# A change to a kernel

A Trainium2 kernel in raw Bass. Each change is traced through the code before it is run; then its result is given, and at the end why.

## The inputs

From the reference program:

~~~python
D_MODEL = 1024
BATCH = 1
SEQ = 512
DEPTH = 2
DEC_BATCH = 1
DEC_SEQ = 256
PAST_LEN = 128
GRID_W = 64
NORM_EPS = 1e-6
GLA_HEADS = 4
GLA_DK = 64
GLA_DV = 128
GLA_RANK = 16
GLA_GATE_NORM = 16.0
GLA_CHUNK = 64
FNET_GROUPS = 4
FNET_GW = 128
ATTN_HEADS = 8
KV_HEADS = 2
HEAD_DIM = 128
ROPE_THETA = 10000.0
Q_BLOCK = 128
FFN_HIDDEN = -(-8 * D_MODEL // (3 * 256)) * 256
AB_IN = 2 * GLA_HEADS * GLA_DK + 2 * GLA_HEADS * GLA_DV + 2 * GLA_RANK + FNET_GROUPS * FNET_GW
AB_OUT = GLA_HEADS * GLA_DV + FNET_GROUPS * FNET_GW
C_IN = (ATTN_HEADS + 2 * KV_HEADS) * HEAD_DIM
kernel_name = 'hybrid_gla_fnet_axial_gqa_encoder'
_drawn_inputs = setup_inputs
def setup_inputs(seed: int = 0) -> dict:
    key = jax.random.key(seed)
    ks = jax.random.split(key, 24)
    ne = (DEPTH + 1) // 2
    no = DEPTH // 2
    f32 = jnp.float32
    def nrm(k, shape, scale):
        return jax.random.normal(k, shape, f32) * scale
    def gain(k, shape):
        return 1.0 + 0.01 * jax.random.normal(k, shape, f32)
    return {
        'x_prompt': nrm(ks[0], (BATCH, SEQ, D_MODEL), 1.0),
        'x_sample': nrm(ks[1], (DEC_BATCH, DEC_SEQ, D_MODEL), 1.0),
        'ab_norm': gain(ks[2], (ne, D_MODEL)),
        'ab_w_in': nrm(ks[3], (ne, D_MODEL, AB_IN), D_MODEL ** -0.5),
        'gla_up_f': nrm(ks[4], (ne, GLA_RANK, GLA_HEADS * GLA_DK), GLA_RANK ** -0.5),
        'gla_bias_f': nrm(ks[5], (ne, GLA_HEADS * GLA_DK), 0.1),
        'gla_up_b': nrm(ks[6], (ne, GLA_RANK, GLA_HEADS * GLA_DK), GLA_RANK ** -0.5),
        'gla_bias_b': nrm(ks[7], (ne, GLA_HEADS * GLA_DK), 0.1),
        'gla_out_norm': gain(ks[8], (ne, GLA_DV)),
        'ab_w_out': nrm(ks[9], (ne, AB_OUT, D_MODEL), AB_OUT ** -0.5),
        'c_norm': gain(ks[10], (no, D_MODEL)),
        'c_w_in': nrm(ks[11], (no, D_MODEL, C_IN), D_MODEL ** -0.5),
        'c_q_norm': gain(ks[12], (no, HEAD_DIM)),
        'c_k_norm': gain(ks[13], (no, HEAD_DIM)),
        'c_w_out': nrm(ks[14], (no, ATTN_HEADS * HEAD_DIM, D_MODEL), (ATTN_HEADS * HEAD_DIM) ** -0.5),
        'ffn_norm': gain(ks[15], (DEPTH, D_MODEL)),
        'ffn_w_gate': nrm(ks[16], (DEPTH, D_MODEL, FFN_HIDDEN), D_MODEL ** -0.5),
        'ffn_w_up': nrm(ks[17], (DEPTH, D_MODEL, FFN_HIDDEN), D_MODEL ** -0.5),
        'ffn_w_down': nrm(ks[18], (DEPTH, FFN_HIDDEN, D_MODEL), FFN_HIDDEN ** -0.5),
    }
def setup_inputs(seed=0):
    import zlib
    import numpy as np
    out = dict(_drawn_inputs(seed))
    spreads = {}
    factors = {'ab_norm': 5.455,
     'gla_bias_f': 4.393,
     'gla_bias_b': 4.549,
     'gla_out_norm': 8.0,
     'c_norm': 8.0,
     'c_q_norm': 23.482,
     'c_k_norm': 8.0,
     'ffn_norm': 5.987}
    for name, (base, spread) in spreads.items():
        noise = np.random.default_rng([zlib.crc32(name.encode()), seed]).standard_normal(out[name].shape)
        drawn = base * np.exp(spread * noise) if base else spread * noise
        out[name] = __import__('jax').numpy.asarray(drawn.astype(out[name].dtype))
    for name, factor in factors.items():
        out[name] = (out[name] * factor).astype(out[name].dtype)
    return out
~~~

## The kernel

This version passes the check below. Parts that the changes do not touch are left out, as marked.

~~~python
from contextlib import ExitStack
import itertools
import numpy as np
import concourse.bass as bass
import concourse.mybir as mybir
from concourse.alu_op_type import AluOpType as ALU
ACT = mybir.ActivationFunctionType
F32 = mybir.dt.float32
F32R = mybir.dt.float32r
AX = mybir.AxisListType
P = 128
D = 1024
KT = D // P
SEQ, DEC = 512, 256
TOK = SEQ + DEC
# ... lines 16 to 19 left out
HEADS, DK, DV, RANK, CHUNK = 4, 64, 128, 16, 64
NCH = TOK // CHUNK
GATE_NORM = 16.0
FG, FW = 4, 128
# ... lines 24 to 30 left out
C_Q, C_K, C_V = 0, HEADS * DK, 2 * HEADS * DK
# ... lines 32 to 72 left out
    before = [_holds[(_half + j) % 4] for j in range(halves)]
# ... lines 74 to 171 left out
def trunk_kernel(nc, x_prompt, x_sample, ab_w_in, ab_w_out, c_w_in, c_w_out, w_gate, w_up, w_down,
                 columns, up_pad, tables, rope, dft, y_prompt, y_sample):
    ctx = ExitStack()
    with ctx:
# ... lines 176 to 183 left out
        A = fresh(2 * KT * KB3)
# ... lines 185 to 210 left out
        ident, mask = tab[:, 0, :], tab[:, 1:3, :]
# ... lines 212 to 226 left out
        qpad = at("qpad", [HEADS, TOK], A)
        kintok = at("kintok", [2, TT, P], A + 4 * KB3)
        state = at("state", [NCH, 2, P], A + 8 * KB3)
        kin = at("kin", [2, TOK], Dreg + 8 * KB3)
        probs_ab = T[0:3] + [at(f"masked{j}", [HEADS * P], A + 12 * KB3 + j * HEADS * P * 4) for j in range(3)]
# ... lines 232 to 250 left out
        unit_ps = ctx.enter_context(nc.psum_tensor("unit_ps", [P, 2, 2, 512], F32))
        misc_ps = ctx.enter_context(nc.psum_tensor("misc_ps", [P, 4, 512], F32))
        def ups(n):
            return unit_ps[:, n % 2, :, 0:HALF]
        banks = unit_ps[:, :, :, :].rearrange("p a b n -> p (a b) n")
# ... lines 256 to 259 left out
            s = HALF_AT[n]
            return wlo[:, s:s + 2, :, :].rearrange("p a k n -> p (a k) n")
        def x_bank(layer, q):
            return 2 * (FREE_SLOT[layer] ^ (q % 2))
        def c_bank(layer):
            return 2 * FREE_SLOT[layer] + 1
        def z_bank(layer):
            return 2 * (1 - FREE_SLOT[layer]) + 1
        def down_banks(layer, j):
            return unit_ps[:, FREE_SLOT[layer] ^ (j % 2), :, 0:HALF]
        ranks_ps = misc_ps[0:2 * RANK, 0:4:3, 0:HALF]
        def sums_ps(g):
            return misc_ps[:, 1, 0:2 * TT] if g == CHAIN["ab"] else misc_ps[:, 0, 0:2 * TT]
        def load_ps(f):
            return misc_ps[:, 1:3, 0:HALF] if f % LOAD_BANKS == 2 else unit_ps[:, f % LOAD_BANKS, :, 0:HALF]
        def two(ap):
            return ap.rearrange("p (a b) -> p a b", a=2)
        def sem(name):
            return ctx.enter_context(nc.semaphore(name))
        x_landed = [sem(f"x_landed{j}") for j in range(QUARTERS)]
        ident_landed, columns_landed, up_landed = sem("ident_landed"), sem("columns_landed"), sem("up_landed")
        rope_landed = sem("rope_landed")
        weights_landed = [sem(f"weights_landed{j}") for j in range(4)]
        hi_split, lo_split = sem("hi_split"), sem("lo_split")
        unit_done, unit_read = sem("unit_done"), sem("unit_read")
        h_hi, h_lo = sem("h_hi"), sem("h_lo")
        h_squared = sem("h_squared")
        sums_ready = sem("sums_ready")
        h_full, n_ready, hp_hi, hp_lo = sem("h_full"), sem("n_ready"), sem("hp_hi"), sem("hp_lo")
        p1_kept, u2_kept, p7_kept = sem("p1_kept"), sem("u2_kept"), sem("p7_kept")
        c11_sum, c21_sum, c22_sum, gate_scaled = sem("c11_sum"), sem("c21_sum"), sem("c22_sum"), sem("gate_scaled")
        y_scaled = sem("y_scaled")
        sq_ready, sq_summed, sum_zeroed = sem("sq_ready"), sem("sq_summed"), sem("sum_zeroed")
        colsum_done, root_done, inv_done = sem("colsum_done"), sem("root_done"), sem("inv_done")
        bc_done, bc_read = sem("bc_done"), sem("bc_read")
        const_ready, minus_ready = sem("const_ready"), sem("minus_ready")
        table_ready = sem("table_ready")
        x_half, last_half = sem("x_half"), sem("last_half")
        half_done, half_read = sem("half_done"), sem("half_read")
        reset_ready = sem("reset_ready")
        vT_done, vT_read = sem("vT_done"), sem("vT_read")
        z_done, z_read, log_ready, log_step = sem("z_done"), sem("z_read"), sem("log_ready"), sem("log_step")
        gate_ready, gate_summed = sem("gate_ready"), sem("gate_summed")
        r_silu = sem("r_silu")
        qpad_zeroed = sem("qpad_zeroed")
        exp_pos, exp_neg, decay_ready = sem("exp_pos"), sem("exp_neg"), sem("decay_ready")
        q_gated, k_gated = sem("q_gated"), sem("k_gated")
        kT_done, kT_read = sem("kT_done"), sem("kT_read")
        kv_done, kv_added, state_sum = sem("kv_done"), sem("kv_added"), sem("state_sum")
        att_done, att_masked = sem("att_done"), sem("att_masked")
        o_done, o_read = sem("o_done"), sem("o_read")
        osq_ready, o_gated = sem("osq_ready"), sem("o_gated")
        mixed_hi, mixed_lo = sem("mixed_hi"), sem("mixed_lo")
        folded, middle_zeroed = sem("folded"), sem("middle_zeroed")
        wave_done, wave_hi, wave_lo = sem("wave_done"), sem("wave_hi"), sem("wave_lo")
        y_done = sem("y_done")
        silu_done, prod_done, act_hi, act_lo = sem("silu_done"), sem("prod_done"), sem("act_hi"), sem("act_lo")
        qk_sq, turn_landed, turn_scaled, rope_gained = sem("qk_sq"), sem("turn_landed"), sem("turn_scaled"), sem("rope_gained")
        qk_cos, qk_sum, qk_hi, qk_lo = sem("qk_cos"), sem("qk_sum"), sem("qk_hi"), sem("qk_lo")
        s_done, s_max, s_neg, s_exp, s_inv, s_norm = (sem("s_done"), sem("s_max"), sem("s_neg"), sem("s_exp"),
                                                      sem("s_inv"), sem("s_norm"))
        pT_done, pT_read, pv_done, pv_hi, pv_lo = (sem("pT_done"), sem("pT_read"), sem("pv_done"), sem("pv_hi"),
                                                   sem("pv_lo"))
        input_passed = sem("input_passed")
        y_turned, y_first, y_second = sem("y_turned"), sem("y_first"), sem("y_second")
        y_stored = sem("y_stored")
        def flip_bank(j):
            return misc_ps[:, 2, :] if j % 2 == 0 else unit_ps[:, 1, 0, :]
        values_bank = unit_ps[:, 1, 1, :]
        def product_source(n):
# ... lines 330 to 335 stand in the diff
            if i < 2 * FG - 1:
                eng.wait_ge(wave_done, i + 1)
            else:
                eng.wait_ge(unit_done, BASE["fnet"] + 1)
        def wave_ps(i):
            tiles = len(FOLDED[i % 2])
            return misc_ps[:, i % 4, 0:tiles * FW].rearrange("p (m n) -> p m n", m=tiles)
        def sample_bank(g):
            return unit_ps[:, 0, g // 2, (g % 2) * DEC:(g % 2 + 1) * DEC]
        def token_product(eng, part, g):
            if part and g < 2:
                eng.wait_ge(y_done, FG - 1 + 2)
            elif not part and g < FG - 1:
                eng.wait_ge(y_done, g + 1)
            else:
                eng.wait_ge(unit_done, BASE["fnet"] + 3 + part)
        block = ctx.enter_context(nc.Block())
        @block.sync
        def _(sp):
            for part in range(QUARTERS):
                features = slice(part * D // QUARTERS, (part + 1) * D // QUARTERS)
                for tiles, source in ((slice(0, SEQ // P), x_prompt), (slice(SEQ // P, TT), x_sample)):
                    sp.dma_start(x_tok[:, tiles, features],
                                 source[:, features].rearrange("(m p) d -> p m d", p=P)).then_inc(x_landed[part], 16)
            turn = itertools.count()
            def free_slot():
                slot, end = LOADS[next(turn)]
                if end is not None:
                    sp.wait_ge(lo_split, end - KT + 1)
                return slot
            def weights(src, kt):
                slot = free_slot()
                sp.dma_start(raws[slot][:, 0:kt, :], src.rearrange("(k p) n -> p k n", p=P)).then_inc(
                    weights_landed[slot], 16)
            def turn_head(i):
                sp.wait_ge(unit_read, reads(BASE["c"] + UNIT_OF[i]))
                if i:
                    sp.wait_ge(qk_sum, i)
                for quarter in range(4):
                    to, of = quarter * HD // 4, (quarter ^ 1) * HD // 4
                    sp.dma_start(T[0][to:to + HD // 4, :], T[2 + i % 2][of:of + HD // 4, :]).then_inc(turn_landed, 16)
            assert free_slot() == RAW_AT[BASE["ab"]][0][0] == 0
            for n, (_, _, c) in enumerate(AB_UNITS[1:]):
                weights(ab_w_in[:, c:c + P], KT)
            for j in range(4):
                slot = free_slot()
                sp.dma_start(raws[slot], dft[j].rearrange("p (k n) -> p k n", k=KT)).then_inc(weights_landed[slot], 16)
            for j in range(KT):
                weights(ab_w_out[:, j * P:(j + 1) * P], KT)
            for layer in range(2):
                if layer:
                    for n, (kind, _, c) in enumerate(C_UNITS):
                        if n - TURN_LOADS in UNIT_OF:
                            turn_head(UNIT_OF.index(n - TURN_LOADS))
                        if kind == "o":
                            weights(c_w_out[0:EARLY_KT[c // P] * P, c:c + P], EARLY_KT[c // P])
                        else:
                            weights(c_w_in[:, c:c + P], KT)
                    for n in range(KT):
                        if len(C_UNITS) + n - TURN_LOADS in UNIT_OF:
                            turn_head(UNIT_OF.index(len(C_UNITS) + n - TURN_LOADS))
                        first = EARLY_KT[n] if n < EARLY_UNITS else 0
                        weights(c_w_out[first * P:, n * P:(n + 1) * P], KT - first)
                first = 0
                for c, tiles in enumerate(CHUNKS):
                    for i in range(tiles):
                        if c == 0 and i == 1:
                            sp.wait_ge(unit_done, BASE[f"gate_up{layer}0"])
                        for mat in (w_gate, w_up):
                            weights(mat[layer][:, (first + i) * P:(first + i + 1) * P], KT)
# ... lines 406 to 409 left out
            def store(rows, tiles, sl):
                sp.dma_start(rows.rearrange("(m p) d -> p m d", p=P), y_tok[:, tiles, sl]).then_inc(y_stored, 16)
            for n in range(KT):
                sl = slice(n * P, (n + 1) * P)
                sp.wait_ge(y_first, n + 1)
                if n == KT - 1:
                    store(y_prompt[0:HALF, sl], slice(0, HT), sl)
                sp.wait_ge(y_second, n + 1)
                if n < KT - 1:
                    store(y_prompt[:, sl], slice(0, SEQ // P), sl)
                else:
                    store(y_prompt[HALF:, sl], slice(HT, SEQ // P), sl)
                store(y_sample[:, sl], slice(SEQ // P, TT), sl)
            sp.wait_ge(y_stored, 16 * (2 * KT + 1))
        @block.tensor
        def _(pe):
# ... lines 426 to 429 left out
            def linear(n, slot, pair, kt, waits, middle=None, ready=None, passed=None):
# ... lines 431 to 434 left out
                for k in range(kt):
# ... lines 436 to 439 left out
                    for h in range(2):
                        last = product3(unit_ps[:, slot, h, 0:HALF], unit_hi(n)[:, k, :], unit_lo(n)[:, k, :],
# ... lines 442 to 446 left out
            def linear_halves(n, slot, pair, kt, waits):
# ... lines 448 to 450 left out
                for h in range(2):
                    for k in range(kt):
                        last = product3(unit_ps[:, slot, h, 0:HALF], unit_hi(n)[:, k, :], unit_lo(n)[:, k, :],
# ... lines 454 to 461 left out
            def broadcast(g):
# ... lines 463 to 467 left out
                for m in range(TT):
                    last = pe.matmul(misc_ps[:, 1 + m // HT, (m % HT) * P:(m % HT + 1) * P],
                                     inv[:, g % 2, m:m + 1].to_broadcast([P, P]), ident, start=True, stop=True)
# ... lines 471 to 491 left out
                for m in range(TT):
                    last = pe.transpose(load_ps(n)[:, m // HT, (m % HT) * P:(m % HT + 1) * P],
                                        x_tok[:, m, n * P:(n + 1) * P], ident)
                last.then_inc(unit_done, 1)
                if n >= 2:
                    gate_ranks(n - 2)
            def turn_keys(d, t):
                pe.wait_ge(k_gated, 2 * d + t + 1)
                if d == 0 and t == 0:
                    pe.wait_ge(vT_read, HEADS)
                elif d and t == 0:
                    pe.wait_ge(state_sum, NS)
                elif d:
                    pe.wait_ge(att_masked, TT)
                for m in range(TT):
                    last = pe.transpose(keys_banks(t)[:, m // HT, (m % HT) * P:(m % HT + 1) * P],
                                        kin[:, t, m * P:(m + 1) * P], ident)
                last.then_inc(kT_done, 1)
            for j, (kind, _, _) in enumerate(AB_UNITS):
                n = BASE["ab"] + j
                if j == 0:
                    for k in (KT - 2, KT - 1):
                        gate_ranks(k)
                elif j == 1:
                    linear(n, n % 2, pairA, KT, (h_lo, KT, reads(BASE["ab"] - 1)),
                           {2: lambda: trunk_sums(CHAIN["ab"], 0), 4: lambda: broadcast(CHAIN["ab"])})
                else:
                    linear(n, n % 2, pairA, KT, (h_lo, KT, reads(n - 2)),
                           passed=input_passed if j == len(AB_UNITS) - 1 else None)
                if AB_UNITS[j - 1][0] == "v":
                    k = AB_UNITS[j - 1][1]
                    pe.wait_ge(unit_read, reads(n - 1))
                    if k == 0:
                        pe.wait_ge(z_read, 4)
                    elif k >= 2:
                        pe.wait_ge(vT_read, k - 1)
                    for m in range(TT):
                        last = pe.transpose(misc_ps[:, 2 * (k % 2) + m // HT, (m % HT) * P:(m % HT + 1) * P],
                                            T[1 + k % 2][:, m * P:(m + 1) * P], ident)
                    last.then_inc(vT_done, 1)
                if j in (2, 3):
                    pe.wait_ge(unit_read, reads(BASE["ab"]))
                    pe.wait_ge(up_landed, 16)
                    pe.wait_ge(bc_read, 1)
                    for t in range(2):
                        dt = 2 * (j - 2) + t
                        if dt >= 2:
                            pe.wait_ge(z_read, dt - 1)
                        for h in range(2):
                            last = pe.matmul(misc_ps[:, 2 * t + h, 0:HALF], upw[0:2 * RANK, dt, :],
                                             ranks[0:2 * RANK, h * HALF:(h + 1) * HALF], start=True, stop=True)
                        last.then_inc(z_done, 1)
                if j == len(AB_UNITS) - 2:
                    for t in range(2):
                        turn_keys(0, t)
            def keys_values(d, i):
                c = STATES[d][i][0]
                rows = slice(c % 2 * CHUNK, (c % 2 + 1) * CHUNK)
                if i >= 2:
                    pe.wait_ge(state_sum, NS * d + i - 1)
                for t in range(2):
                    for e in range(2):
                        last = pe.matmul(misc_ps[e * DK:(e + 1) * DK, i % 2, t * P:(t + 1) * P],
                                         kintok[rows, t, c // 2, e * DK:(e + 1) * DK],
                                         v_ab[rows, c // 2, (2 * t + e) * DV:(2 * t + e + 1) * DV],
                                         start=True, stop=True)
                last.then_inc(kv_done, 1)
            def chunk_scores(d, r):
                m = ORDER[d][r][0]
                pe.wait_ge(q_gated, 2 * d + 2)
# ... lines 562 to 570 stand in the diff
                pe.wait_ge(osq_ready, r + 1)
                for h in range(HEADS):
                    at_column = 2 * (h * TT + m)
                    last = pe.matmul(unit_ps[:, 1, 0, at_column:at_column + 2], o_sq[:, r % 3, h, :], ones[:, :],
                                     start=True, stop=True)
                if r == TT - 1:
                    last.then_inc(colsum_done, HEADS)
            def tile_output(d, r):
                m, states = ORDER[d][r]
                pe.wait_ge(att_masked, TT * d + r + 1)
                pe.wait_ge(state_sum, NS * d + states)
                if d or r >= 2:
                    pe.wait_ge(o_read, TT * d + r - 1)
                else:
                    pe.wait_ge(unit_read, reads(BASE["fnet"] - 1))
                inter = [c for c in (2 * m, 2 * m + 1) if c not in FIRSTS[d]]
                for t in range(2):
                    for h in (2 * t, 2 * t + 1):
                        last = pe.matmul(unit_ps[:, 0, r % 2, h * P:(h + 1) * P], v_ab[:, m, h * DV:(h + 1) * DV],
                                         probs_ab[r][:, h * P:(h + 1) * P], start=h == 0, stop=h == HEADS - 1 and not inter)
                    for c in inter:
                        o = (c % 2) * CHUNK
                        out = unit_ps[:, 0, r % 2, :].rearrange("p (h i) -> p h i", h=HEADS)
                        last = pe.matmul(out[:, 2 * t:2 * t + 2, o:o + CHUNK], state[:, c, t, :],
                                         qpad[:, 2 * t:2 * t + 2, c * CHUNK:(c + 1) * CHUNK],
                                         start=False, stop=t == 1 and c == inter[-1])
                last.then_inc(o_done, 1)
                if d == 0 and r in (3, 4):
                    turn_keys(1, r - 3)
                if d and r >= 2:
                    head_column_sums(r - 2)
            for d in range(2):
                pe.wait_ge(kT_read, 2 * d + 2)
                for i in range(NS):
                    keys_values(d, i)
                    if 0 <= i - 2 < TT:
                        chunk_scores(d, i - 2)
                    if i >= 3 and i % 2:
                        tile_output(d, (i - 3) // 2)
                for r in (TT - 2, TT - 1):
                    tile_output(d, r)
            for r in (TT - 2, TT - 1):
                head_column_sums(r)
            def broadcast_head(h):
                pe.wait_ge(inv_done, CHAIN["o"] + HEADS)
                if h >= 2:
                    pe.wait_ge(bc_read, CHAIN["o"] + h - 1)
                else:
                    pe.wait_ge(o_read, 2 * TT)
                for m in range(TT):
                    last = pe.matmul(unit_ps[:, h % 2, m // HT, (m % HT) * P:(m % HT + 1) * P],
                                     inv_o[:, h * TT + m:h * TT + m + 1].to_broadcast([P, P]), ident,
                                     start=True, stop=True)
                last.then_inc(bc_done, 1)
            n = BASE["fnet"]
            for i in range(2 * FG):
                g, b, part = i // 2, i % 4, i % 2
                if i == 0:
                    pe.wait_ge(lo_split, n - KT + 1)
                    pe.wait_ge(folded, FOLDS * FG)
                    pe.wait_ge(att_masked, 2 * TT)
                    pe.wait_ge(state_sum, 2 * NS)
                if i >= 4:
                    pe.wait_ge(wave_lo, i - 3)
                for m in FOLDED[part]:
                    odd, at_column = SINES[m], (m - FOLDED[part][0]) * FW
                    middle_tile = m == FOLDED[part][len(FOLDED[part]) // 2]
                    last = pe.matmul(misc_ps[:, b, at_column:at_column + FW], f_ab[:, g, m * P:(m + 1) * P],
                                     turns[:, odd, :], start=True, stop=True)
                    if middle_tile:
                        last = pe.matmul(misc_ps[0:2, b, at_column:at_column + FW], middle[:, g, part, :],
# ... lines 642 to 646 left out
            for j in range(2):
                n = BASE["fnet"] + 1 + j
                pe.wait_ge(lo_split, n - KT + 1)
                for g in range(FG):
                    for kk in range(2):
                        k = 2 * j + kk
                        last = product3(misc_ps[:, g, :], wave[:, 0, g, k, :], wave[:, 1, g, k, :],
# ... lines 654 to 714 left out
            def turn_output(f, halves):
                for h in halves:
# ... lines 717 to 722 left out
                    for m in range(HT):
                        last = pe.transpose(misc_ps[:, 2 * (f % 2) + h, m * P:(m + 1) * P],
# ... lines 725 to 796 left out
            def head_sums(i):
# ... lines 798 to 800 left out
                for m in range(TT):
                    last = pe.matmul(misc_ps[:, bank, 2 * m:2 * m + 2], T[1][:, m * P:(m + 1) * P], ones[:, :],
                                     start=True, stop=True)
                last.then_inc(colsum_done, 1)
            def attention_scores(j):
# ... lines 806 to 809 left out
                q = slice(s0 + qt * P, s0 + (qt + 1) * P)
                kv = h // (AH // KVH)
                last = product3(misc_ps[:, j % 2, 0:ln], pairB[:, h, 0, q], pairB[:, h, 1, q],
# ... lines 813 to 834 left out
            def between(slot):
                for what, i in PLAN.get(slot, ()):
# ... lines 837 to 846 left out
                    elif what == "values_turn":
# ... lines 848 to 850 left out
                        for m in range(TT):
                            last = pe.transpose(unit_ps[:, 1, m // HT, (m % HT) * P:(m % HT + 1) * P],
# ... lines 853 to 855 left out
            for j, (kind, _, _) in enumerate(C_UNITS):
                n = BASE["c"] + j
                pe.wait_ge(lo_split, n - KT + 1)
                for slot in range(8):
# ... lines 860 to 866 left out
                    for k in range(kt * (slot % 4) // 4, kt * (slot % 4 + 1) // 4):
# ... lines 868 to 871 left out
                        tokens = slice(half * HALF, (half + 1) * HALF)
                        last = product3(unit_ps[:, 0, half, 0:HALF], unit_hi(n)[:, k, :], unit_lo(n)[:, k, :],
# ... lines 874 to 891 left out
        def _(act):
# ... lines 893 to 937 left out
            def decays(dt):
# ... lines 939 to 946 left out
                end = slice(CHUNK - 1, TOK, CHUNK) if d == 0 else slice(0, TOK, CHUNK)
# ... lines 948 to 962 left out
            for j, (kind, k, _) in enumerate(AB_UNITS):
# ... lines 964 to 966 left out
                if AB_UNITS[j - 1][0] == "v":
                    k_last = AB_UNITS[j - 1][1]
                    values_turned(k_last + 1, misc_ps[:, 2 * (k_last % 2):2 * (k_last % 2) + 2, 0:HALF],
# ... lines 970 to 991 left out
            for m in range(TT):
                act.wait_ge(o_done, m + 1)
                act.activation(o_ab[:, :, m * P:(m + 1) * P], unit_ps[:, 0, m % 2, :].rearrange("p (h i) -> p h i", h=HEADS),
# ... lines 995 to 1005 left out
            act.activation(root_o[:, :], unit_ps[:, 1, 0, 0:2 * HEADS * TT:2], ACT.Sqrt, scale=1.0 / DV,
# ... lines 1007 to 1016 left out
            for part, (s0, ln) in enumerate(((0, SEQ), (SEQ, DEC))):
                if part:
                    ahead(BASE["fnet"] + 3)
                for g in range(FG):
                    token_product(act, part, g)
                    act.activation(pairB[:, HEADS + g, 0, s0:s0 + ln], sample_bank(g) if part else misc_ps[:, g, :],
# ... lines 1023 to 1040 left out
            def project(seg, layer):
                full, sums, parts = H_FULL * layer, N_SUMS * layer, H_PARTS * layer
                first, second = slice(0, HALF), slice(HALF, TOK)
                for f in range(KT):
                    n = BASE[seg] + f
                    if f < HK:
# ... lines 1047 to 1049 left out
                        gained(layer, f, T[0], slice(0, TOK))
# ... lines 1051 to 1062 left out
                    gained(layer, f, tile, slice(0, TOK))
# ... lines 1064 to 1097 left out
            def second_copied(f):
                act.wait_ge(y_turned, 2 * f + 2)
                act.activation(y_tok[:, HT:, f * P:(f + 1) * P],
                               misc_ps[:, 2 * (f % 2) + 1, 0:HALF].rearrange("p (m e) -> p m e", m=HT),
# ... lines 1102 to 1150 left out
            def head_root(i):
# ... lines 1152 to 1154 left out
                if QK[i][1] == "q":
                    act.activation(root[:, g % 2, :], misc_ps[:, 3, 0:2 * TT:2], ACT.Sqrt,
                                   bias=cols[:, COL["eps_sum"]:COL["eps_sum"] + 1]).then_inc(root_done, 1)
                else:
                    act.activation(root[:, g % 2, :], misc_ps[:, 0, 0:2 * TT:2], ACT.Sqrt, scale=1.0 / HD,
# ... lines 1160 to 1167 left out
            def exponentials(j):
# ... lines 1169 to 1172 left out
                act.activation(probs[j % 3][:, 0:ln], misc_ps[:, j % 2, 0:ln], ACT.Exp,
# ... lines 1174 to 1193 left out
            for slot in range(SLOTS):
# ... lines 1195 to 1203 left out
                for what, i in PLAN.get(slot, ()):
# ... lines 1205 to 1212 left out
                    elif what == "values_turn":
                        values_turned(HEADS + i + 1, unit_ps[:, 1, :, 0:HALF], v_c[:, :, i * HD:(i + 1) * HD])
# ... lines 1215 to 1220 left out
        def _(dve):
# ... lines 1222 to 1254 left out
            def gain_lo(f, gain, pair, tile):
# ... lines 1256 to 1258 left out
                dve.scalar_tensor_tensor(pair[:, tile, 1, :], x[:, tile, :], col, pair[:, tile, 0, :].bitcast(F32),
                                         ALU.mult, ALU.subtract).then_inc(h_lo, 1)
            def load_lo(f):
                dve.wait_ge(h_hi, f + 1)
                dve.scalar_tensor_tensor(two(pairA[:, f, 1, :]), load_ps(f), cols[:, COL["ab"] + f:COL["ab"] + f + 1],
                                         two(pairA[:, f, 0, :].bitcast(F32)), ALU.mult, ALU.subtract).then_inc(h_lo, 1)
# ... lines 1265 to 1269 left out
            def trunk_norm(g):
                inverse(g)
                dve.wait_ge(bc_done, broadcasts(g))
                dve.tensor_copy(rstd[:, :, :], misc_ps[:, 1:3, 0:HALF]).then_inc(bc_read, 1)
# ... lines 1274 to 1282 left out
            for layer in range(2):
                dve.tensor_scalar(minus[:, layer, :], cols[:, COL[f"ffn{layer}"]:COL[f"ffn{layer}"] + HK], -1.0, None,
                                  ALU.mult).then_inc(minus_ready, 1)
# ... lines 1286 to 1296 left out
            def fourier_input(g, n):
# ... lines 1298 to 1301 left out
                dve.tensor_tensor(two(f_tile[g][:, :]), ups(n), rstd[:, :, :], ALU.mult).then_inc(unit_read, 1)
            def fold(g, n):
                f = f_tile[g]
                dve.wait_ge(unit_read, reads(n))
                for s0, ln in ((0, SEQ), (SEQ, DEC)):
                    first, mirrored = f[:, s0 + 1:s0 + ln // 2], f[:, s0 + ln - 1:s0 + ln // 2:-1]
                    for odd, op in enumerate((ALU.add, ALU.subtract)):
                        to = s0 + odd * ln // 2
                        dve.tensor_tensor(f_ab[:, g, to + 1:to + ln // 2], first, mirrored, op).then_inc(folded, 1)
                dve.tensor_copy(f_ab[:, g, 0:TOK:SEQ], f[:, 0:TOK:SEQ]).then_inc(folded, 1)
                dve.tensor_copy(middle[:, g, :, 0], f[:, SEQ // 2:TOK:TOK // 2]).then_inc(folded, 1)
            trunk_norm(CHAIN["ab"])
            dve.wait_ge(reset_ready, 3)
            dve.wait_ge(middle_zeroed, 2)
            for j, (kind, k, _) in enumerate(AB_UNITS):
                n = BASE["ab"] + j
                if j == len(AB_UNITS) - 1:
                    break
                dve.wait_ge(unit_done, n + 1)
                if kind == "l":
                    dve.tensor_tensor(two(ranks[0:2 * RANK, :]), ranks_ps, rstd[0:2 * RANK], ALU.mult).then_inc(unit_read, 1)
                elif kind == "q":
                    dve.scalar_tensor_tensor(two(q_ab[:, k, :]), ups(n), DK ** -0.5, rstd[:, :, :], ALU.mult,
                                             ALU.mult).then_inc(unit_read, 1)
                elif kind == "v":
                    if k >= 2:
                        dve.wait_ge(vT_done, k - 1)
                    dve.tensor_tensor(two(T[1 + k % 2][:, :]), ups(n), rstd[:, :, :], ALU.mult).then_inc(unit_read, 1)
                elif kind == "f":
                    fourier_input(k, n)
                    fold(k, n)
                else:
                    out = {"k": k_ab, "r": r_ab}[kind]
                    dve.tensor_tensor(two(out[:, k, :]), ups(n), rstd[:, :, :], ALU.mult).then_inc(unit_read, 1)
                if j:
                    ahead(n)
                if j in (2, 3):
                    d = j - 2
                    for dt in (2 * d, 2 * d + 1):
                        dve.wait_ge(z_done, dt + 1)
                        bank = 2 * (dt % 2)
                        dve.tensor_scalar(two(gcum[:, dt, :]), misc_ps[:, bank:bank + 2, 0:HALF],
                                          cols[:, COL["bias"] + dt:COL["bias"] + dt + 1], None, ALU.add).then_inc(z_read, 1)
                if j in (3, 5):
                    d = (j - 3) // 2
                    for dt in (2 * d, 2 * d + 1):
                        dve.wait_ge(log_ready, dt + 1)
                        if dt:
                            dve.wait_ge(gate_summed, dt)
                        dve.scalar_tensor_tensor(T[5][:, :], gcum[:, dt, :], 0.0, T[3 + dt % 2][:, :], ALU.min,
                                                 ALU.subtract).then_inc(gate_ready, 1)
                        dve.wait_ge(gate_ready, dt + 1)
                        step = 1 if d == 0 else -1
                        dve.tensor_tensor_scan(gcum[:, dt, ::step], reset[:, d, ::step], T[5][:, ::step], 0.0, ALU.mult,
                                               ALU.add).then_inc(gate_summed, 1)
            def queries(d, t, tokens, last_part):
                dve.wait_ge(exp_pos, 2 * d + t + 1)
                for e in range(2):
                    rows = slice(e * DK, (e + 1) * DK)
                    last = dve.tensor_tensor(qpad[rows, 2 * t + e, tokens], q_ab[rows, t, tokens],
                                             decayed[t][rows, tokens], ALU.mult)
                if last_part:
                    last.then_inc(q_gated, 1)
            def next_state(d, i):
                c, nxt, first = STATES[d][i]
                dve.wait_ge(kv_done, NS * d + i + 1)
                kv = misc_ps[:, i % 2, 0:2 * P].rearrange("p (t e) -> p t e", t=2)
                decay = dec[:, 2 * d:2 * d + 2, c].unsqueeze(2).to_broadcast([P, 2, P])
                if not first:
                    dve.wait_ge(state_sum, NS * d + i)
                    dve.tensor_tensor(kv_sum[:, :, :], kv, state[:, c, :, :], ALU.add).then_inc(kv_added, 1)
                    dve.wait_ge(kv_added, sum(not f for _, _, f in (STATES[0] + STATES[1])[0:NS * d + i + 1]))
                    kv = kv_sum[:, :, :]
# ... lines 1375 to 1383 stand in the diff
                dve.wait_ge(o_done, TT + r + 1)
                dve.wait_ge(o_read, TT)
                dve.tensor_tensor(o, unit_ps[:, 0, r % 2, :].rearrange("p (h i) -> p h i", h=HEADS), o,
                                  ALU.add).then_inc(o_read, 1)
                if r:
                    gate_output(r - 1)
            def gate_output(r):
                m = ORDER[1][r][0]
                o = o_ab[:, :, m * P:(m + 1) * P]
                dve.wait_ge(osq_ready, r + 1)
                dve.scalar_tensor_tensor(o, o, cols[:, COL["out"]:COL["out"] + 1], r_ab[:, :, m * P:(m + 1) * P],
                                         ALU.mult, ALU.mult).then_inc(o_gated, 1)
            dve.wait_ge(input_passed, 1)
            for t in range(2):
                queries(0, t, slice(0, TOK), True)
            dve.wait_ge(folded, FOLDS * (FG - 1))
            dve.wait_ge(unit_done, BASE["fnet"])
            for d in range(2):
                if d:
                    dve.wait_ge(o_done, SEQ // P)
                    for t in range(2):
                        queries(1, t, slice(0, SEQ), False)
                    dve.wait_ge(o_done, TT)
                    for t in range(2):
                        queries(1, t, slice(SEQ, TOK), True)
                    dve.wait_ge(r_silu, 4)
                dve.wait_ge(decay_ready, 2 * d + 2)
                for i in range(NS):
                    next_state(d, i)
                    if d == 0 and i == 1:
                        fourier_input(FG - 1, BASE["fnet"] - 1)
                    if d == 0 and i == NS - 1:
                        fold(FG - 1, BASE["fnet"] - 1)
                    if 0 <= i - 2 < TT:
                        masked(d, i - 2)
                    if d and i >= 5 and i % 2:
                        both_directions((i - 5) // 2)
            for r in (3, 4, 5):
                both_directions(r)
            gate_output(TT - 1)
            dve.wait_ge(root_done, CHAIN["o"] + HEADS)
            dve.reciprocal(inv_o[:, :], root_o[:, :]).then_inc(inv_done, HEADS)
            ahead(BASE["fnet"] - 1)
            def head_out(h):
                t = T[3 + h % 2]
                dve.wait_ge(bc_done, CHAIN["o"] + h + 1)
                dve.tensor_tensor(two(t[:, :]), two(o_ab[:, h, :]), unit_ps[:, h % 2, :, 0:HALF],
                                  ALU.mult).then_inc(bc_read, 1)
                dve.wait_ge(mixed_hi, h + 1)
                dve.tensor_tensor(pairB[:, h, 1, :], t[:, :], pairB[:, h, 0, :].bitcast(F32),
                                  ALU.subtract).then_inc(mixed_lo, 1)
            dve.wait_ge(o_gated, TT)
            for i in range(2 * FG):
                g, tiles = i // 2, slice(FOLDED[i % 2][0], FOLDED[i % 2][-1] + 1)
                dve.wait_ge(wave_hi, i + 1)
                dve.tensor_tensor(wave[:, 1, g, tiles, :], wave_ps(i), wave[:, 0, g, tiles, :].bitcast(F32),
                                  ALU.subtract).then_inc(wave_lo, 1)
            for j in range(3):
                ahead(BASE["fnet"] + j)
                for h in ((0, 1), (2,), (3,))[j]:
                    head_out(h)
            for part, (s0, ln) in enumerate(((0, SEQ), (SEQ, DEC))):
                if part:
                    ahead(BASE["fnet"] + 3)
                for g in range(FG):
                    dve.wait_ge(mixed_hi, HEADS + FG * part + (g | part) + 1)
                    dve.tensor_tensor(pairB[:, HEADS + g, 1, s0:s0 + ln], sample_bank(g) if part else misc_ps[:, g, :],
                                      pairB[:, HEADS + g, 0, s0:s0 + ln].bitcast(F32), ALU.subtract).then_inc(mixed_lo, 1)
            def part_lo(count, combined, f, source):
                dve.wait_ge(hp_hi, count)
                dve.tensor_tensor(hpair[:, combined, f % HK, 1, :], source, hpair[:, combined, f % HK, 0, :].bitcast(F32),
                                  ALU.subtract).then_inc(hp_lo, 1)
            def project(seg, layer):
                full, sums, parts = H_FULL * layer, N_SUMS * layer, H_PARTS * layer
                gains = COL[f"ffn{layer}"]
                first, second = slice(0, HALF), slice(HALF, TOK)
# ... lines 1460 to 1466 left out
                def differences(f):
# ... lines 1468 to 1470 left out
                    dve.scalar_tensor_tensor(nsum[:, 1, :], x[:, k, second], cols[:, gains + k:gains + k + 1], tile[:, second],
                                             ALU.mult, ALU.subtract).then_inc(n_ready, 1)
                    dve.wait_ge(n_ready, sums + HK + 3 * k + 1)
                    dve.scalar_tensor_tensor(nsum[:, 0, :], x[:, k, first], minus[:, layer, k:k + 1], nsum[:, 1, :],
                                             ALU.mult, ALU.add).then_inc(n_ready, 1)
# ... lines 1476 to 1507 left out
                dve.tensor_tensor(x[:, f, first], unit_ps[:, n % 2, 0, 0:HALF], x[:, f, first], ALU.add).then_inc(x_half, 1)
# ... lines 1509 to 1513 left out
                dve.tensor_tensor(x[:, f, second], unit_ps[:, n % 2, 1, 0:HALF], x[:, f, second], ALU.add).then_inc(unit_read, 1)
# ... lines 1515 to 1526 left out
            def first_copied(f):
                dve.wait_ge(y_turned, 2 * f + 1)
                dve.tensor_copy(y_tok[:, 0:HT, f * P:(f + 1) * P],
                                misc_ps[:, 2 * (f % 2), 0:HALF].rearrange("p (m e) -> p m e", m=HT)).then_inc(y_first, 1)
            def last_tile(n):
                f, units = KT - 1, 2 * KT * len(CHUNKS)
                for h in range(2):
                    tokens = slice(h * HALF, (h + 1) * HALF)
# ... lines 1535 to 1540 left out
                    dve.tensor_tensor(T[1][:, tokens], down_banks(1, f)[:, h, :], rstd[:, h, :], ALU.mult).then_inc(
# ... lines 1542 to 1546 left out
            def down(layer, c, q, r=None, gain=None, pair=None):
                stored = layer == 1 and c == len(CHUNKS) - 1
                for f in range(KT):
# ... lines 1550 to 1558 left out
                    dve.tensor_tensor(two(T[1][:, :]), down_banks(layer, f), rstd[:, :, :], ALU.mult).then_inc(
# ... lines 1560 to 1572 left out
            def ffn(layer, acts, nxt):
# ... lines 1574 to 1578 left out
                for c, tiles in enumerate(CHUNKS):
                    for i in range(tiles):
# ... lines 1581 to 1599 left out
                        if q % FT == 0:
                            g = CHAIN[f"ffn{layer}"]
                            dve.wait_ge(bc_done, broadcasts(g))
                            dve.tensor_copy(rstd[:, :, :], misc_ps[:, 1:3, 0:HALF]).then_inc(bc_read, 1)
# ... lines 1604 to 1608 left out
                        dve.tensor_tensor(T[0][:, 0:HALF], T[0][:, 0:HALF], rstd[:, 0, :], ALU.mult).then_inc(gate_scaled, 1)
                        ahead(n + 5)
                        dve.wait_ge(unit_done, n + 7)
                        dve.tensor_tensor(T[0][:, HALF:], banks[:, xb, 0:HALF], rstd[:, 1, :], ALU.mult).then_inc(gate_scaled, 1)
# ... lines 1613 to 1615 left out
                        dve.tensor_tensor(T[1][:, :], T[0][:, :], T[1][:, :], ALU.mult).then_inc(prod_done, 1)
# ... lines 1617 to 1621 left out
            def evacuate_half(j, half):
                n, (kind, k, _) = BASE["c"] + j, C_UNITS[j]
                ps = unit_ps[:, 0, half, 0:HALF]
                dve.wait_ge(unit_done if half else half_done, n + 1 if half else j + 1)
                if kind == "v":
                    done = dve.tensor_tensor(v_flat[k][:, half * HALF:(half + 1) * HALF], ps, rstd[:, half, :], ALU.mult)
# ... lines 1628 to 1630 left out
                else:
# ... lines 1632 to 1636 left out
                    done = dve.tensor_tensor(T[2 + i % 2][:, half * HALF:(half + 1) * HALF], ps, rstd[:, half, :], ALU.mult)
# ... lines 1638 to 1645 left out
            def turned(i):
                dve.wait_ge(turn_landed, 4 * 16 * (i + 1))
                dve.wait_ge(rope_gained, 2 if QK[i][1] == "k" else 4)
                dve.tensor_tensor(T[0][:, :], T[0][:, :], ropes[:, 1, :], ALU.mult).then_inc(turn_scaled, 1)
# ... lines 1650 to 1652 left out
                if QK[i][1] == "k":
                    dve.wait_ge(qk_sum, i + 1)
                    dve.wait_ge(bc_done, broadcasts(CHAIN["qk"] + i))
                    dve.tensor_tensor(two(T[4][:, :]), two(T[4][:, :]), misc_ps[:, 1:3, 0:HALF], ALU.mult).then_inc(bc_read, 1)
            def largest(j):
# ... lines 1658 to 1661 left out
                dve.reduce_max(negmax[:, j % 2, 0:1], misc_ps[:, j % 2, 0:ln], AX.X).then_inc(s_max, 1)
                dve.wait_ge(s_max, j + 1)
                dve.wait_ge(inv_done, CHAIN["qk"] + KVH + h + 1)
                dve.tensor_scalar(negmax[:, j % 2, 1:2], negmax[:, j % 2, 0:1],
                                  q_scale[:, h, s0 // P + qt:s0 // P + qt + 1], -1.0, ALU.mult, ALU.mult).then_inc(s_neg, 1)
            def normalized(j):
# ... lines 1668 to 1671 left out
                dve.tensor_scalar(probs[j % 3][:, 0:ln], probs[j % 3][:, 0:ln], expsum[:, j % 2, 1:2], None,
                                  ALU.mult).then_inc(s_norm, 1)
# ... lines 1674 to 1701 left out
        def _(pool):
# ... lines 1703 to 1713 left out
            def keys(dt):
                pool.wait_ge(exp_neg, dt + 1)
                pool.tensor_tensor(kin[:, dt % 2, :], k_ab[:, dt % 2, :], T[4][:, :], ALU.mult).then_inc(k_gated, 1)
# ... lines 1717 to 1721 left out
            for e in range(2):
                if e:
                    pool.wait_ge(qpad_zeroed, 1)
                pool.memset(qpad[e * DK:(e + 1) * DK, 1 - e:HEADS:2, :], 0.0).then_inc(qpad_zeroed, 1)
# ... lines 1726 to 1733 left out
            for i, (n, kind, k) in enumerate(QK):
# ... lines 1735 to 1742 left out
                pool.tensor_tensor(T[4][:, :], T[2 + i % 2][:, :], ropes[:, 0, :], ALU.mult).then_inc(qk_cos, 1)
# ... lines 1744 to 1752 left out
def _rope():
# ... lines 1754 to 1757 left out
    for fn in (np.cos, np.sin):
        rows = []
        for d in range(HD):
            pos = (t // GRID_W if d < half else t % GRID_W).astype(np.float32)
            sign = -1 if fn is np.sin and d % half < half // 2 else 1
            rows.append(sign * fn(pos * inv[d % (half // 2)]))
        out.append(np.stack(rows))
    return np.concatenate(out, axis=1).astype(np.float32)
def _dft():
# ... lines 1767 to 1769 left out
    def half(n):
        c, s = cs(n)
        rows = np.concatenate([c[:n // 2], -s[:n // 2]]) / np.sqrt(n * FW)
        rows[n // 2] = c[n // 2] / np.sqrt(n * FW)
        return rows.reshape(n // P, P, n)
    out = np.zeros((4, P, SLOT))
    out[0, :, 0:2 * FW] = np.concatenate(cs(FW), axis=1)
    both = half(SEQ)
    for j in range(2):
        out[1 + j] = np.concatenate([both[2 * j], both[2 * j + 1]], axis=1)
# ... lines 1780 to 1812 left out
~~~

## The check

Each version is built for the chip and then run in the instruction-level simulator with its race detector on. The run must end, and the outputs must be finite and agree with the reference within bounds. A version can fail by a data race, a semaphore race, a deadlock, NaN or inf, wrong values, a read of memory that it has not written, or a refusal by the build. The simulator fills memory that was never written with NaN and refuses most reads of bytes that still belong to an earlier tile.

## Change 1, to the kernel above

~~~diff
--- before.py
+++ after.py
@@ -330,6 +330,11 @@
             (gate, _), (up, _) = RAW_AT[n]
             return (raws[gate][:, 0:HK, :], raws[gate][:, HK:, :], wsum[1][:, :, :], raws[gate][:, 0:HK, :],
                     wsum[0][:, :, :], raws[up][:, HK:, :], wsum[1][:, :, :])[PAIR_OF[n][1]]
+        def scores_ps(d, r):
+            if d:
+                return misc_ps[:, 2 + r % 2, :].rearrange("p (t e i) -> p e t i", t=2, e=2)
+            both = misc_ps[:, 2:4, 0:2 * P] if r % 2 == 0 else unit_ps[:, 1, :, 0:2 * P]
+            return both.rearrange("p e (t i) -> p e t i", t=2)
         def keys_banks(t):
             return misc_ps[:, 2 * t:2 * t + 2, :]
         def wave_product(eng, i):
@@ -562,9 +567,11 @@
                 pe.wait_ge(qpad_zeroed, 2)
                 if r >= 2:
                     pe.wait_ge(att_masked, TT * d + r - 1)
-                for h in range(HEADS):
-                    last = pe.matmul(misc_ps[:, 2 + r % 2, h * P:(h + 1) * P], kin[:, h // 2, m * P:(m + 1) * P],
-                                     qpad[:, h, m * P:(m + 1) * P], start=True, stop=True)
+                for t in range(2):
+                    for e in range(2):
+                        rows = slice(0, P) if d else slice(e * DK, (e + 1) * DK)
+                        last = pe.matmul(scores_ps(d, r)[:, e, t, :], kin[rows, t, m * P:(m + 1) * P],
+                                         qpad[rows, 2 * t + e, m * P:(m + 1) * P], start=True, stop=True)
                 last.then_inc(att_done, 1)
             def head_column_sums(r):
                 m = ORDER[1][r][0]
@@ -1375,9 +1382,9 @@
                 dve.tensor_tensor(state[:, nxt, :, :], kv, decay, ALU.mult).then_inc(state_sum, 1)
             def masked(d, r):
                 dve.wait_ge(att_done, TT * d + r + 1)
-                dve.tensor_tensor(probs_ab[r][:, 0:HEADS * P].rearrange("p (h i) -> p h i", h=HEADS),
-                                  misc_ps[:, 2 + r % 2, :].rearrange("p (h i) -> p h i", h=HEADS),
-                                  mask[:, d, :].unsqueeze(1).to_broadcast([P, HEADS, P]), ALU.mult).then_inc(att_masked, 1)
+                dve.tensor_tensor(probs_ab[r][:, 0:HEADS * P].rearrange("p (t e i) -> p e t i", t=2, e=2), scores_ps(d, r),
+                                  mask[:, d, :].unsqueeze(1).unsqueeze(1).to_broadcast([P, 2, 2, P]),
+                                  ALU.mult).then_inc(att_masked, 1)
             def both_directions(r):
                 m = ORDER[1][r][0]
                 o = o_ab[:, :, m * P:(m + 1) * P]
~~~

### Trace

1. Hunks in order.
 - New helper `scores_ps(d, r)`. For d=1 it is one bank, `misc_ps` 2 + r%2, viewed with axes (e, t, i). For d=0 and r even it is `misc_ps` banks 2 and 3, columns 0:256. For d=0 and r odd it is `unit_ps[:, 1, 0:2, 0:256]`.
 - `chunk_scores` loops over t and e. In d=0 the contraction covers rows e*64..e*64+63; in d=1 it covers all 128.
 - `masked` reads `scores_ps`, writes `probs_ab[r]` through a (t e i) to (e t i) view, and broadcasts the mask to [P, 2, 2, P]. No semaphore changes.

2. Are the shapes right? `misc_ps[:, 2:4, 0:2*P]` is [128, 2, 256], and "p e (t i)" with t=2 gives i=128. `unit_ps` is [P, 2, 2, 512], so `unit_ps[:, 1, :, 0:256]` is also [128, 2, 256]. For d=1, 512 splits as 2·2·128. Then `scores_ps(d, r)[:, e, t, :]` is [128, 128] in each case, inside one bank: at d=0 bank e, columns t*128; at d=1 columns (2t+e)*128, which is the old h*P.

3. Does head order survive? The head in the matmul is `qpad[rows, 2*t+e, ...]` with `kin[rows, t, ...]`, and the old line used `kin[:, h // 2]`, so h = 2t+e agrees. The output view puts (e, t) at column (2t+e)*128 of `probs_ab[r]`. `tile_output` reads `probs_ab[r][:, h * P:(h + 1) * P]`, the same place. For h=1 (t=0, e=1) the scores come from d=0 bank 1, columns 0:128, and go to columns 128:256. Correct.

4. Does dropping half the rows change the sum? `queries` writes `qpad[rows, 2 * t + e, tokens]` with rows e*64..e*64+63. The pool clears `qpad[e * DK:(e + 1) * DK, 1 - e:HEADS:2, :]`, which is the opposite half: e=0 clears partitions 0..63 of heads 1 and 3; e=1 clears 64..127 of heads 0 and 2. The omitted rows are those zeros, so the value is the same.

5. Are the operands legal? Both matmul operands start at partition 0 or 64 together, with 64 rows. `keys_values` already contracts 64 rows starting at 0 or 64. The output starts at partition 0 with 128 partitions.
 The vector operation has one PSUM tensor input and an SBUF mask, and writes fp32 to SBUF. It has three free dimensions, (e, t, i). The Trainium skill's page on DVE scalar operands gives `s3s3d3_tt` three 3-D patterns, and the SBUF page says partitions come from dim 0 with a separate channel count, so three free dimensions fit. The input reads two adjacent banks in d=0, with an e step of 512 elements.

6. Row tiles. With d=0, the e=0 matmul uses rows 0..63 and e=1 uses rows 64..127, so neighbours can run at the same time. The PSUM page states that TensorE writes from different row tiles into one bank and quadrant collide. Order is (t0,e0), (t0,e1), (t1,e0), (t1,e1); for r=0 the banks are misc 2, 3, 2, 3, and for r=1 they are unit 1/0, 1/1, 1/0, 1/1. Each neighbouring pair differs in bank. The same-bank matmuls share a row tile.
 The neighbours outside are `keys_values` on misc bank i%2, that is 0 or 1, and `tile_output` on `unit_ps[:, 0, ...]`. Neither shares a bank with the scores. In d=1 one bank holds all four heads, but `rows` is `slice(0, P)`, so there is only one row tile.

7. Flags. Each score matmul is `start=True, stop=True` in disjoint columns. Clearing bits for the bank does not remove finished data, and no open accumulation group lives in these banks: the accumulating `tile_output` group is in `unit_ps` slot 0.

8. Who last used `unit_ps` slot 1 before scores(0,1)? Units write slot n%2. Weighted units begin at n = KT = 8, as `lo_split, n - KT + 1` indicates. AB_IN is 512 + 1024 + 32 + 512 = 2080, which is one 32-wide unit and sixteen 128-wide ones: 17 units, n = 8..24. So BASE["fnet"] = 25, and the last unit, 24, is in slot 0. This fits `tile_output`, whose slot-0 write waits for `reads(BASE["fnet"] - 1)`. Slot 1 last held unit 23.

9. Is unit 23 read by then? PE waits before scores(0,1), at i=3: `keys_values(0,3)` waits `state_sum` >= 2. That increment is in `next_state(0,1)`, after the whole DVE unit loop, whose trip j=15 reads unit 23. The VectorE queue is strict FIFO, and before any state step DVE passes `dve.wait_ge(folded, FOLDS * (FG - 1))`. If unit 23 is the third f unit, its fold waited for `unit_read`, so its completion is explicit. If it is another kind, the read still stands ahead in DVE's order.
 Had unit 24 been in slot 1, the read in `fourier_input(FG - 1, ...)` would follow `next_state(0,1)` and be uncovered; the parity of step 8 closes that.

10. Reuse between trips. For r>=2, PE waits `att_masked` >= TT*d + r - 1. At d=0, r=2 that is 1: masked(0,0) has released misc 2 and 3. At r=3 it is 2: masked(0,1) has released slot 1. At r=5 it is 4: masked(0,3) is done. At r=0 the target now includes bank 3; `kT_read` >= 2 before the loop says both initial key copies have left misc 0..3.
 Scores(0,1) no longer touches misc 3 while masked(0,0) reads it, so no bank meeting arises.

11. Later users. `turn_keys(1, 0)` writes misc 0 and 1 after `state_sum` NS, not the score banks. `turn_keys(1, 1)` writes misc 2 and 3 after `att_masked` >= 6, so masked(0,4) is finished. For d=1, `kT_read` >= 4 precedes scores on misc 2 and 3. `head_column_sums` writes slot 1 bank 0 only in d=1 after `att_masked` >= 9, so masked(0,5) has left slot 1. `broadcast_head` comes later still.

12. ACT in this window reads `unit_ps[:, 0, m % 2, :]`, slot 0, and key copies from misc. Some ACT lines in the AB loop are left out; every printed unit kind up to j=15 is evacuated by DVE. DVE's masked read of slot 1 therefore meets only PE, ordered by `att_done` and `att_masked`.

13. Any cycle? No wait was added, and the increments remain one per call. Counts for masked stay at 6 per direction.

14. Weighing: the riskiest new access is scores(0,1) writing `unit_ps` slot 1, closed by `pe.wait_ge(state_sum, NS * d + i - 1)` at i=3 together with the even index of unit 24. Second is the row-tile overlap, closed by e selecting the bank. No fault was found; the forecast is that the version passes.

Verdict before the run: it passes the check (chance of passing: 91 in 100).

### Result

The version passed the check. It also gave the right result on a Trainium2 chip.

## Why change 1 passed

A near version failed with a data race:

~~~text
PsumBankConflict: PSUM bank conflict (core 0): DVE READ(misc_ps) and the earlier PE WRITE(misc_ps) both use PSUM bank 6, partitions 0-31, and nothing orders them: the earlier instruction is PE instruction #943 and engine DVE is only synchronized with PE instructions through #936.
Prior Instruction I-1681 :  PE Matmult out=[dt.float32@misc_ps_set+1408:[[2048, 128], [1, 128]]] in=[dt.float32@qpad_88_set+1664:[[3072, 64], [1, 128]], dt.float32@kin_91_set+896:[[1536, 64], [1, 128]]] start_tensor_calc=True stop_tensor_calc=True tile_size=(64, 128) tile_position=(0, 0) 
[cut]
~~~

From that version to this one:

~~~diff
--- before.py
+++ after.py
@@ -331,6 +331,9 @@
             return (raws[gate][:, 0:HK, :], raws[gate][:, HK:, :], wsum[1][:, :, :], raws[gate][:, 0:HK, :],
                     wsum[0][:, :, :], raws[up][:, HK:, :], wsum[1][:, :, :])[PAIR_OF[n][1]]
-        def scores_ps(r):
-            return misc_ps[:, 2:4, (r % 2) * 2 * P:(r % 2 + 1) * 2 * P].rearrange("p e (t i) -> p e t i", t=2)
+        def scores_ps(d, r):
+            if d:
+                return misc_ps[:, 2 + r % 2, :].rearrange("p (t e i) -> p e t i", t=2, e=2)
+            both = misc_ps[:, 2:4, 0:2 * P] if r % 2 == 0 else unit_ps[:, 1, :, 0:2 * P]
+            return both.rearrange("p e (t i) -> p e t i", t=2)
         def keys_banks(t):
             return misc_ps[:, 2 * t:2 * t + 2, :]
@@ -567,6 +570,6 @@
                 for t in range(2):
                     for e in range(2):
-                        rows = slice(e * DK, (e + 1) * DK)
-                        last = pe.matmul(scores_ps(r)[:, e, t, :], kin[rows, t, m * P:(m + 1) * P],
+                        rows = slice(0, P) if d else slice(e * DK, (e + 1) * DK)
+                        last = pe.matmul(scores_ps(d, r)[:, e, t, :], kin[rows, t, m * P:(m + 1) * P],
                                          qpad[rows, 2 * t + e, m * P:(m + 1) * P], start=True, stop=True)
                 last.then_inc(att_done, 1)
@@ -1380,5 +1383,5 @@
             def masked(d, r):
                 dve.wait_ge(att_done, TT * d + r + 1)
-                dve.tensor_tensor(probs_ab[r][:, 0:HEADS * P].rearrange("p (t e i) -> p e t i", t=2, e=2), scores_ps(r),
+                dve.tensor_tensor(probs_ab[r][:, 0:HEADS * P].rearrange("p (t e i) -> p e t i", t=2, e=2), scores_ps(d, r),
                                   mask[:, d, :].unsqueeze(1).unsqueeze(1).to_broadcast([P, 2, 2, P]),
                                   ALU.mult).then_inc(att_masked, 1)
~~~

PE may run one score tile ahead of DVE: scores for r wait only for `att_masked` at `TT * d + r - 1`, so `masked(d, r - 1)` may still be reading. Consecutive trips must therefore use different PSUM banks. `scores_ps(d, r)` provides this: for d=0, misc banks 2 and 3 on even r and `unit_ps` slot 1 on odd r; for d=1, the single bank 2 + r%2.

The near version kept misc banks 2 and 3 on every trip and changed only the columns, `(r % 2) * 2 * P`. Its message names PSUM bank 6, which is misc bank 2. Offset 1408 is 1024 + 384, so e=0, t=1 on an odd trip. The qpad offset 1664 = 2·768 + 128 gives head 2, m=1. The pair is likely scores(0,1) against the read in `masked(0, 0)`. Disjoint columns do not help, because the PSUM page's rule is per bank and 32-partition quadrant, reads against writes included.

Two concurrent row tiles also must not share a bank and quadrant. In d=0, e selects both the bank and the rows; in d=1, where one bank holds all heads, `slice(0, P)` keeps a single row tile. The 64-row form is exact because the dropped `qpad` rows are zeroed by the Pool memset.

The trace in hindsight. The forecast was right. Step 10 decided it: the wait releases only trip r-2, and alternate banks cover trip r-1; steps 8, 9 and 11 cover the borrowed `unit_ps` slot, and step 6 the row tiles. The counts hold on recount: AB_IN 2080, 17 units, last unit 24 in slot 0, `state_sum` 2 at i=3, `att_masked` 4 at r=5. Step 8 infers `BASE` from `lo_split, n - KT + 1`, and step 12 rests partly on left-out ACT lines. The simulator pass settles both for the race detector; the correct chip result settles the legality of the 64-row operands and the four-dimensional views.

To carry over. When PSUM score tiles are moved or split by row group, list for each trip the banks written and the banks the still-permitted earlier read uses; separate columns of one bank are no separation. Check also that concurrent row tiles never share a bank and quadrant.
